# A change to a kernel

A Trainium2 kernel in raw Bass for eight cores. Each change is traced through the code before it is run; then its result is given, and at the end why.

## The inputs

From the reference program:

~~~python
D_MODEL = 1024
BATCH = 1
SEQ = 2048
DEPTH = 1
CONV_WIDTH = D_MODEL
CONV_K = 3
MLA_HEADS = 8
QK_NOPE = 128
QK_ROPE = 64
V_HEAD = 128
Q_LORA = 384
KV_LORA = 256
MLA_WIDTH = MLA_HEADS * V_HEAD
ROPE_THETA = 10000.0
Q_BLOCK = 128
EPS = 1e-6
_SEGMENTS = [CONV_WIDTH, CONV_WIDTH, CONV_WIDTH, CONV_WIDTH,
             Q_LORA, KV_LORA, QK_ROPE, MLA_WIDTH,
             D_MODEL, D_MODEL]
N_IN = int(sum(_SEGMENTS))
SPLIT_POINTS = [int(v) for v in np.cumsum(_SEGMENTS)[:-1]]
kernel_name = "hybrid_conv_mla_gated_merge"
_drawn_inputs = setup_inputs
def setup_inputs(seed: int = 0) -> dict:
    key = jax.random.key(seed)
    ks = jax.random.split(key, 20)
    f32 = jnp.float32
    def w(k, shape, fan_in):
        return jax.random.normal(k, shape, f32) * (fan_in ** -0.5)
    def gain(k, shape):
        return 1.0 + 0.01 * jax.random.normal(k, shape, f32)
    x = jax.random.normal(ks[0], (BATCH, SEQ, D_MODEL), f32)
    c = jax.random.normal(ks[1], (BATCH, D_MODEL), f32)
    positions = jnp.broadcast_to(jnp.arange(SEQ, dtype=jnp.int32)[None, :], (BATCH, SEQ))
    return {
        "x": x,
        "c": c,
        "positions": positions,
        "w_ada": w(ks[2], (DEPTH, D_MODEL, 3 * D_MODEL), D_MODEL) * 0.1,
        "b_ada": 0.01 * jax.random.normal(ks[3], (DEPTH, 3 * D_MODEL), f32),
        "g_pre": gain(ks[4], (DEPTH, D_MODEL)),
        "w_in": w(ks[5], (DEPTH, D_MODEL, N_IN), D_MODEL),
        "conv_w": w(ks[6], (DEPTH, CONV_K, CONV_WIDTH), CONV_K),
        "w_conv_out": w(ks[7], (DEPTH, CONV_WIDTH, D_MODEL), CONV_WIDTH),
        "g_q": gain(ks[8], (DEPTH, Q_LORA)),
        "w_uq": w(ks[9], (DEPTH, Q_LORA, MLA_HEADS * (QK_NOPE + QK_ROPE)), Q_LORA),
        "g_kv": gain(ks[10], (DEPTH, KV_LORA)),
        "w_ukv": w(ks[11], (DEPTH, KV_LORA, MLA_HEADS * (QK_NOPE + V_HEAD)), KV_LORA),
        "w_mla_out": w(ks[12], (DEPTH, MLA_WIDTH, D_MODEL), MLA_WIDTH),
        "w_out": w(ks[13], (DEPTH, D_MODEL, D_MODEL), D_MODEL),
        "g_post": gain(ks[14], (DEPTH, D_MODEL)),
    }
def setup_inputs(seed=0):
    import zlib
    import numpy as np
    out = dict(_drawn_inputs(seed))
    spreads = {}
    factors = {'b_ada': 5.474,
     'g_pre': 8.0,
     'g_q': 22.993,
     'w_uq': 6.15,
     'g_kv': 24.445,
     'w_ukv': 3.416,
     'w_mla_out': 3.444,
     'g_post': 64.0}
    for name, (base, spread) in spreads.items():
        noise = np.random.default_rng([zlib.crc32(name.encode()), seed]).standard_normal(out[name].shape)
        drawn = base * np.exp(spread * noise) if base else spread * noise
        out[name] = __import__('jax').numpy.asarray(drawn.astype(out[name].dtype))
    for name, factor in factors.items():
        out[name] = (out[name] * factor).astype(out[name].dtype)
    return out
~~~

## The kernel

This version passes the check below. Parts that the changes do not touch are left out, as marked.

~~~python
from contextlib import ExitStack
import numpy as np
import concourse.bass as bass
from concourse import mybir
CORES = 8
P = 128
SEQ, D = 2048, 1024
KD = D // P
SB = SEQ // P
RUN = P // CORES
OWN = SB * RUN
TB = OWN // P
# ... lines 13 to 15 left out
EXT = OWN + HALO
EXT_AT = [*range(0, EXT - P, P), EXT - P]
HEADS, NOPE, ROPE, VD = 8, 128, 64, 128
HALF = ROPE // 2
Q_LORA, KV_LORA = 384, 256
KQ, KL = Q_LORA // P, KV_LORA // P
KVW = KV_LORA + ROPE
# ... lines 23 to 26 left out
CH = 512
# ... lines 28 to 44 left out
    for _ in range(n - 1):
# ... lines 46 to 58 left out
UNITS = []
TILES = []
FIRST = 5
# ... lines 62 to 64 left out
GKV_IN, HMASK_IN, INVF_IN = (D, KV_LORA), (D + KV_LORA, HALO), (D + KV_LORA + HALO, HALF)
# ... lines 66 to 69 left out
    at = START_LOADS.index
    when = {(n, k): max(at(("xt", n)), at(("scale", k)) + 1, at(("kw", 2 * k // KD))) for n in range(FIRST) for k in range(KD)}
    return sorted(when, key=lambda p: (when[p], p[0], p[1]))
START_PRODUCTS = start_products()
START_FIRST, START_LAST = {}, {}
for _n, _k in START_PRODUCTS:
# ... lines 76 to 78 left out
W_TILES = []
def _unit(kind, i, tile=None):
    if tile is not None and tile not in W_TILES:
        W_TILES.append(tile)
        TILES.append(tile)
    UNITS.append((kind, i, W_TILES.index(tile) if tile is not None else None))
def _behind(*work):
    EXTRA.setdefault(len(UNITS) - 1, []).append(work)
def _plan():
# ... lines 88 to 94 left out
    for i in range(KD):
        for kind in "vcbz":
# ... lines 97 to 102 left out
            if kind == "z" or (kind == "b" and i % 2):
                TILES.append(("stat", stat))
                stat += 1
        if 1 <= i <= KL + 1:
            _unit("kvb", i - 1)
    for j in range(KD):
        _unit("ga", j, ("w1", w1 + j))
# ... lines 110 to 126 stand in the diff
            _behind("square", 2 * j - 2, 2 * j)
    w1 += KD
    for pair in range(HEADS // 2):
        _unit("q", pair, ("uq", pair))
        if pair == 0:
# ... lines 132 to 138 left out
        if pair in (0, 2):
            _unit("kt", (2 + pair // 2, KL))
    for j in range(KD):
# ... lines 142 to 146 left out
        if j in (1, 2, 4, 5, 7):
            first = {1: 4, 2: 6, 4: 8, 5: 10, 7: 12}[j]
# ... lines 149 to 151 left out
    for j in range(KD):
# ... lines 153 to 155 left out
        if j == 2:
            _behind("high", 3)
            _behind("low", 2)
        if j == 5:
            _behind("low", 3)
        if j in (0, 1, 3, 4):
            _unit("kt", (2 + j // 3, j % 3))
    for first in (0, HEADS // 4):
# ... lines 164 to 169 stand in the diff
TAB_UNITS = range(SB - 5, SB)
W_FINAL = len(W_TILES)
for _t in [("uv", i) for i in range(2)] + [("mo", i) for i in range(KD)] + [("wo", i) for i in range(KD)]:
    W_TILES.append(_t)
    TILES.append(_t)
UNIT_AT = {(kind, i): n for n, (kind, i, _) in enumerate(UNITS)}
# ... lines 176 to 178 left out
for _n, (_, _, _j) in enumerate(UNITS):
    if _j is not None:
        LAST_USE[_j] = _n
N_UNITS = len(UNITS)
# ... lines 183 to 195 left out
for _kind, _i, _ in UNITS:
# ... lines 197 to 203 left out
def latent_columns(i):
    n = ROPE if i == KL else P
    return slice(i * P, i * P + n), slice(i * D, i * D + KD * n), n
F_EARLY = 2
# ... lines 208 to 219 stand in the diff
    GROUPS.append([_keys[i:i + 4] for i in range(0, len(_keys), 4)])
CHUNK_N, BANK_USE = {}, {}
_uses = [0] * 4
for _ch in CHUNKS:
    for _b, _c, _bank, _, _ in _ch:
        CHUNK_N[_b, _c] = len(CHUNK_N)
# ... lines 226 to 230 left out
for _u, _g in enumerate(GROUPS):
    for _i, _keys in enumerate(_g):
        for _b, _, _ in _keys:
# ... lines 234 to 237 left out
for _u, _g in enumerate(GROUPS):
# ... lines 239 to 241 left out
def attention_steps():
    steps = [("scores", -1, i) for i in range(len(CHUNKS[0]))]
    late = []
    for u in range(len(A_UNITS)):
        n_s = len(CHUNKS[u + 1]) if u + 1 < len(A_UNITS) else 0
        done = late
        late = []
        for i in range(max(len(GROUPS[u]) + 1, n_s)):
# ... lines 250 to 253 left out
            if 1 <= i <= len(GROUPS[u]):
                steps.append(("sum", u, i - 1))
                if done:
                    steps.append(("out", u, done.pop(0)))
                late += [b for b, j, _ in GROUPS[u][i - 1] if j == b]
        for b in done:
            steps.append(("out", u, b))
# ... lines 261 to 266 stand in the diff
    if _s[0] == "turn":
        P_LAST[_s[1]] = max(P_LAST.get(_s[1], 0), _n)
def build(nc, xo, xtok, pos, cst, crow, gkv, invf, hmask, wada, xall, xt, w1, kvw, uq, qr, uk, uv, mo, wo, out):
    with ExitStack() as ctx:
        sem = lambda name: ctx.enter_context(nc.semaphore(name))
        sems = lambda name, n: [sem(f"{name}{i}") for i in range(n)]
        psum = ctx.enter_context(nc.psum_tensor("psum", [P, 8, CH], F32))
        base = (nc.sbuf_base + 63) // 64 * 64
        def at(name, kib, shape, dt=F32):
            return nc.alloc_sbuf_tensor_at(name, [P] + list(shape), dt, offset=base + int(kib * 1024))
        ones = at("ones", 0, [P])
        ident = at("ident", 0.5, [P])
# ... lines 279 to 283 left out
        g_col = at("g_col", 1.9375, [KD])
# ... lines 285 to 297 left out
        gg = at("gg", 9.5625, [D])
# ... lines 299 to 304 left out
        R = 13.5625
        raw_a = at("raw", R, [RAW, 1024])
        ol_lo = at("ol_lo", R, [KL, HEADS, OWN], F32R)
# ... lines 308 to 314 left out
        pt_hi = at("pt_hi", R + 16, [3, CH], F32R)
        pt_lo = at("pt_lo", R + 22, [3, CH], F32R)
# ... lines 317 to 330 left out
        ol_hi = at("ol_hi", R, [KL, HEADS, OWN], F32R)
        R += 16
        x_raw = [at(f"x_raw{n}", R + 4 * n, [1024]) for n in range(4)]
        h_hi = at("h_hi", R, [KD, EXT], F32R)
        h_lo = at("h_lo", R + 9, [KD, EXT], F32R)
        kw_lo = at("kw_lo", R + 18, [KD, KVW], F32R)
# ... lines 337 to 360 left out
        kw_hi = at("kw_hi", R + 38, [KD, KVW], F32R)
# ... lines 362 to 367 left out
        y_hi = at("y_hi", R, [KD, OWN], F32R)
        y_lo = at("y_lo", R + 8, [KD, OWN], F32R)
        gate_a = at("gate_a", R + 16, [KD, OWN])
        q_sq = at("q_sq", R + 20, [KQ, OWN])
        pos_i = at("pos_i", R, [TABLE], I32)
        pos_f = at("pos_f", R + 0.125, [TABLE])
        inv_f = at("inv_f", R + 37.75, [HALF])
# ... lines 375 to 381 stand in the diff
        kT_lo = at("kT_lo", R + 16, [KL, SEQ], F32R)
        kn_hi = at("kn_hi", R + 32, [SB, KV_LORA], F32R)
        kn_lo = at("kn_lo", R + 48, [SB, KV_LORA], F32R)
# ... lines 385 to 388 left out
        o_hi = at("o_hi", R + 40, [HEADS, OWN], F32R)
        o_lo = at("o_lo", R + 48, [HEADS, OWN], F32R)
        m_hi = at("m_hi", R + 56, [KD, OWN], F32R)
        m_lo = at("m_lo", R + 64, [KD, OWN], F32R)
# ... lines 393 to 404 left out
        x_in = sems("x_in", FIRST)
# ... lines 406 to 434 left out
        diag_ready = sem("diag_ready")
# ... lines 436 to 438 left out
        whi = sem("whi")
        wlo = sem("wlo")
        wo_used = sem("wo_used")
        kw_hi_r = sem("kw_hi_r")
        kw_lo_r = sem("kw_lo_r")
        p_full = sem("p_full")
# ... lines 445 to 460 left out
        kn_lo_r = sem("kn_lo_r")
# ... lines 462 to 469 left out
        t_free = sems("t_free", 2)
        pt_hi_r = sem("pt_hi_r")
        pv_done = sem("pv_done")
        iv_step = sem("iv_step")
        acc_free = sem("acc_free")
        ol_hi_r = sem("ol_hi_r")
        f_full = sem("f_full")
        f_free = sems("f_free", 8)
        og_hi_r = sem("og_hi_r")
# ... lines 479 to 481 left out
        m_lo_r = sem("m_lo_r")
# ... lines 483 to 491 left out
        def wait_free(eng, n):
            eng.wait_ge(p_free[n % 8], n // 8 + 1)
        def free(ins, n):
            ins.then_inc(p_free[n % 8], 1)
        def unit(*key):
            return UNIT_AT[key]
        def w_split(j):
            if j < W_FINAL:
                slot = (j - FIRST) % RING
                return w_hi[:, slot, :], w_lo[:, slot, :]
            f = j - W_FINAL
            return f_hi[:, f % RING_F, :], f_lo[:, f % RING_F, :]
        def w_buffer_free(eng, j):
# ... lines 505 to 507 left out
            if j < W_FINAL:
                eng.wait_ge(p_full, LAST_USE[j - RING] + 1)
# ... lines 510 to 534 left out
        for n, (kind, i, _) in enumerate(UNITS):
            if kind in ("v", "z", "zz", "kt", "q", "qrt", "qt"):
                ACT_UNITS[n] = len(ACT_UNITS) + 1
        def key_columns(k):
            half = 2 * D
# ... lines 540 to 543 left out
        def _(sp):
# ... lines 545 to 572 left out
            def load_start(t):
# ... lines 574 to 576 left out
                elif kind == "kw":
                    for part in range(KL + 1):
                        _, part_i, width = latent_columns(part)
                        first = part_i.start + i * KD // 2 * width
# ... lines 581 to 638 left out
        def _(pool):
# ... lines 640 to 687 left out
        def _(act):
# ... lines 689 to 739 left out
            def y_high(i):
                act.wait_ge(y_ready, i + 1)
                act.activation(y_hi[:, i, :], y_t[:, i % 2, :], ACT.Copy).then_inc(yhi_r, 1)
            def key_extra(what, first=0, end=0):
# ... lines 744 to 756 left out
                elif what == "high":
                    blocks = slice(4 * first, 4 * first + 4)
                    act.wait_ge(lat_n, 4 * first + 4)
                    act.activation(kn_hi[:, blocks, :], lat[:, blocks, :], ACT.Copy).then_inc(kn_hi_r, 1)
            place = START
            for n, (kind, i, _) in enumerate(UNITS):
# ... lines 763 to 767 left out
                if kind == "qlat":
                    act.wait_ge(p_full, n + 1)
                    act.activation(q_lat[:, i, :], bank(n)[:, 0:OWN], ACT.Copy)
                    free(act.activation(q_sq[:, i, :], bank(n)[:, 0:OWN], ACT.Square), n)
                elif kind == "v":
# ... lines 773 to 775 left out
                    act.wait_ge(p_full, n + 1)
                    if i >= 2:
                        wait_free(act, unit("c", i - 2))
# ... lines 779 to 789 left out
                elif kind in ("z", "zz"):
                    act.wait_ge(p_full, n + 1)
                    if kind == "zz" and i < 2:
                        wait_free(act, unit("z", KD - 2 + i))
                        act.wait_ge(rotated, 2 * TB)
                    elif i >= 2:
                        wait_free(act, unit(kind, i - 2))
# ... lines 797 to 799 left out
                elif kind in ("ga", "gb"):
# ... lines 801 to 805 left out
                    act.wait_ge(p_full, n + 1)
# ... lines 807 to 810 left out
                elif kind == "gg":
                    act.wait_ge(p_full, n + 1)
                    free(act.activation(gg[:, i * CH:(i + 1) * CH], bank(n), ACT.Copy), n)
                elif kind == "kvb":
                    cols, _, width = latent_columns(i)
                    act.wait_ge(p_full, n + 1)
# ... lines 817 to 824 left out
                elif kind == "kt":
# ... lines 826 to 828 left out
                    act.wait_ge(p_full, n + 1)
                    act.activation(dst, bank(n), ACT.Copy).then_inc(u_act, 1)
                elif kind == "q":
                    act.wait_ge(p_full, n + 1)
                    if i == 0:
                        act.wait_ge(wlo, DEEP_LAST - FIRST + 1)
                    act.activation(qd_hi[:, two_heads(i), :], bank(n).rearrange("p (h t) -> p h t", h=2), ACT.Copy).then_inc(u_act, 1)
                elif kind == "qrt":
                    tb, half = i
                    act.wait_ge(p_full, n + 1)
                    act.activation(turned_rows(tb, half), bank(n).rearrange("p (b n) -> p b n", b=8), ACT.Copy).then_inc(u_act, 1)
                elif kind == "qt":
                    pair, a = i
                    act.wait_ge(p_full, n + 1)
# ... lines 843 to 848 left out
            def exponentials(u, first, end):
                for b, c, s_bank, off, w in CHUNKS[u][first:end]:
                    if c == 0:
                        act.wait_ge(nm_ready, b + 1)
                    if off == 0 and u >= 2:
                        act.wait_ge(t_full, P_LAST[u - 2] + 1)
                    act.activation(probs[:, u % 2, off:off + w], psum[:, s_bank, 0:w], ACT.Exp,
                                   bias=neg_max[:, b:b + 1], scale=SCALE,
                                   accum_out=row_sum[:, b, c:c + 1]).then_inc(s_free[s_bank], 1)
            exponentials(0, 0, len(CHUNKS[0]))
            for what, u, i in STEPS:
                if what == "turn":
                    k, g = TURNS[what, u, i], GROUP_N[u, i]
                    w = P * len(GROUPS[u][i])
                    act.wait_ge(t_full, k + 1)
                    if g >= 3:
                        act.wait_ge(pv_done, GROUP_END[g - 3] + 1)
# ... lines 866 to 871 stand in the diff
                    k = TURNS[what, u, i]
                    act.wait_ge(t_full, k + 1)
                    for a in range(KL):
# ... lines 875 to 881 stand in the diff
                act.wait_ge(f_free[h % 4], h // 4 + 1)
                act.activation(o_hi[:, h, :], o_g[:, h, :], ACT.Copy).then_inc(og_hi_r, 1)
            prepare(W_TILES[W_FINAL + 4])
            for n in range(KD):
                prepare(W_TILES[W_FINAL + RING_F + n])
                act.wait_ge(m_ready, n + 1)
                act.activation(m_hi[:, n, :], m_a2[:, n, :], ACT.Copy).then_inc(m_hi_r, 1)
# ... lines 889 to 891 left out
            for tb in range(TB):
                for f in range(2):
# ... lines 894 to 897 left out
                    act.activation(sq_o[:, f, :], psum[:, q, :], ACT.Square, accum_out=o_ss[:, tb, f:f + 1]).then_inc(o_sq_r, 1)
# ... lines 899 to 901 left out
        def _(dve):
            def newton(r, root, mean, step, done):
                dve.reciprocal(r, root).then_inc(step, 1)
                dve.wait_ge(step, done + 1)
                dve.scalar_tensor_tensor(out=root, in0=r, scalar=-0.5, in1=r, op0=ALU.mult, op1=ALU.mult).then_inc(step, 1)
                dve.wait_ge(step, done + 2)
                dve.tensor_tensor(root, root, mean, ALU.mult).then_inc(step, 1)
                dve.wait_ge(step, done + 3)
                dve.scalar_tensor_tensor(out=r, in0=root, scalar=1.5, in1=r, op0=ALU.add, op1=ALU.mult).then_inc(step, 1)
                dve.wait_ge(step, done + 4)
# ... lines 912 to 919 left out
            def prepare(t):
# ... lines 921 to 923 left out
                elif t in W_AT:
# ... lines 925 to 927 left out
                    dve.wait_ge(whi, j - FIRST + 1)
# ... lines 929 to 931 left out
            def tree(half):
                rows = squares[:, half * KD // 2:(half + 1) * KD // 2, :]
                dve.wait_ge(sq_ready, half + 1)
                dve.tensor_tensor(rows[:, 0:2, :], rows[:, 0:2, :], rows[:, 2:4, :], ALU.add).then_inc(sqs_ready, 1)
                dve.wait_ge(sqs_ready, 2 * half + 1)
# ... lines 937 to 940 left out
            def own_root():
                dve.wait_ge(ss_ready, 1)
                dve.tensor_scalar(r_o[:, 0, :], psum[:, R_BANK, 0:len(EXT_AT)], 1.0 / D, EPS, ALU.mult, ALU.add).then_inc(ro_step, 1)
# ... lines 944 to 961 left out
            def key_low(k):
                dve.wait_ge(kw_hi_r, k + 1)
                subtract(dve, kw_lo[:, k, :], kw_s[:, k, :], kw_hi[:, k, :]).then_inc(kw_lo_r, 1)
# ... lines 965 to 981 left out
            def y_low(i):
                dve.wait_ge(yhi_r, i + 1)
                subtract(dve, y_lo[:, i, :], y_t[:, i % 2, :], y_hi[:, i, :]).then_inc(ylo_r, 1)
# ... lines 985 to 1008 left out
            def key_extra(what, first=0, end=0):
                if what == "level":
                    for b in range(first, end):
                        dve.scalar_tensor_tensor(out=lat[:, b, :], in0=lat[:, b, :], scalar=r_tok[:, b:b + 1],
                                                 in1=kv_bias[:, 0:KV_LORA], op0=ALU.mult, op1=ALU.add).then_inc(lat_a, 1)
                elif what == "mean":
                    dve.wait_ge(lat_sq, SB)
                    dve.tensor_scalar(kv_t[:, 0, :], kv_ss[:], 1.0 / KV_LORA, EPS, ALU.mult, ALU.add).then_inc(lt_step, 1)
# ... lines 1017 to 1019 left out
                elif what == "low":
                    blocks = slice(4 * first, 4 * first + 4)
                    dve.wait_ge(kn_hi_r, first + 1)
                    dve.wait_ge(p_full, unit("kt", (first, KL - 1)) + 1)
                    subtract(dve, kn_lo[:, blocks, :], lat[:, blocks, :], kn_hi[:, blocks, :]).then_inc(kn_lo_r, 1)
            place = START
            for n, (kind, i, _) in enumerate(UNITS):
# ... lines 1027 to 1032 left out
                if kind == "v":
# ... lines 1034 to 1048 left out
                    if i >= 2:
                        wait_free(dve, unit("c", i - 2))
                    dve.wait_ge(u_act, ACT_UNITS[n])
                    free(dve.tensor_tensor(v_t[:, i % 2, OWN:EXT], bank(n)[:, OWN:EXT], half_mask[:], ALU.mult), n)
                elif kind == "c":
                    dve.wait_ge(p_full, n + 1)
                    wait_free(dve, unit("v", i))
# ... lines 1056 to 1072 left out
                elif kind == "b":
                    dve.wait_ge(p_full, n + 1)
# ... lines 1075 to 1078 left out
                elif kind == "z":
# ... lines 1080 to 1084 left out
                    wait_free(dve, unit("b", i))
# ... lines 1086 to 1093 left out
                elif kind == "ga" and i == 6:
                    dve.wait_ge(st_root, 1)
                    newton(r_tok[:], st_t[:, 1, :], st_t[:, 0, :], st_step, 1)
                    wait_free(dve, unit("kvb", KL))
                elif kind == "ga" and i == 1:
# ... lines 1099 to 1102 left out
                    dve.tensor_scalar(cos_t[:], cos_t[:], 1.0, None, ALU.add).then_inc(tab_sin, 1)
                    dve.wait_ge(tab_sin, 4)
                    dve.wait_ge(gate_done, KD)
                    dve.tensor_tensor(g_col[:], ada[:, 2 * KD:], consts[:, C_BADA + 2 * KD:C_BADA + 3 * KD],
# ... lines 1107 to 1116 stand in the diff
                    free(dve.tensor_tensor(m_a[:, i, :], x, gate_a[:, i, :], ALU.mult), n)
# ... lines 1118 to 1123 stand in the diff
                    wait_free(dve, n)
                    dve.sem_inc(qs_step, 1)
                elif kind == "kv":
                    if i in TAB_UNITS:
                        first = TAB_UNITS.index(i)
# ... lines 1129 to 1153 left out
                elif kind == "qr":
                    tb, half = i
# ... lines 1156 to 1158 left out
                    dve.wait_ge(p_full, n + 1)
# ... lines 1160 to 1165 left out
                    if half:
                        dve.wait_ge(p_full, unit("qrt", (tb, 0)) + 1)
# ... lines 1168 to 1171 left out
                elif kind == "qrt":
                    tb, half = i
# ... lines 1174 to 1177 left out
                elif kind == "qt":
                    pair, a = i
# ... lines 1180 to 1187 left out
            def row_maximum(u, i):
                b, c, s_bank, _, w = CHUNKS[u][i]
                dve.wait_ge(s_full, CHUNK_N[b, c] + 1)
                dve.tensor_reduce(row_max[:, b, c:c + 1], psum[:, s_bank, 0:w], AX.X, ALU.max).then_inc(mx_step, 1)
# ... lines 1192 to 1202 left out
            def normalise(b):
                for c in range(b // 4 + 1):
                    s_bank, use = BANK_USE[b, c]
                    dve.wait_ge(s_free[s_bank], use + 1)
# ... lines 1207 to 1210 left out
                dve.wait_ge(pv_done, BLOCK_END[b] + 1)
# ... lines 1212 to 1215 left out
            for what, u, i in STEPS:
                if what == "scores":
                    row_maximum(u + 1, i)
                elif what == "turn":
                    k, g = TURNS[what, u, i], GROUP_N[u, i]
                    w = P * len(GROUPS[u][i])
                    dve.wait_ge(pt_hi_r, g + 1)
                    subtract(dve, pt_lo[:, g % 3, 0:w], psum[:, 4 + k % 2, 0:w], pt_hi[:, g % 3, 0:w]).then_inc(t_free[k % 2], 1)
# ... lines 1224 to 1229 left out
                elif what == "out":
                    k = TURNS[what, u, i]
                    dve.wait_ge(ol_hi_r, KL * i + KL)
# ... lines 1233 to 1235 left out
                    ins.then_inc(t_free[k % 2], 1)
            def gated_low(h):
                dve.wait_ge(og_hi_r, h + 1)
                subtract(dve, o_lo[:, h, :], o_g[:, h, :], o_hi[:, h, :]).then_inc(og_lo_r, 1)
            def gated(h):
                dve.wait_ge(f_full, h + 1)
                dve.tensor_tensor(o_g[:, h, :], psum[:, h % 4, 0:OWN], zgate[:, h, :], ALU.mult).then_inc(f_free[h % 4], 1)
# ... lines 1243 to 1250 left out
            def merged_low(n):
                dve.wait_ge(m_hi_r, n + 1)
                subtract(dve, m_lo[:, n, :], m_a2[:, n, :], m_hi[:, n, :]).then_inc(m_lo_r, 1)
            for n in range(KD):
                prepare(W_TILES[W_FINAL + RING_F + n])
                dve.wait_ge(f_full, HEADS + n + 1)
                dve.wait_ge(og_lo_r, HEADS)
                dve.wait_ge(gb_in, 16)
                dve.wait_ge(ma_in, 16)
                dve.tensor_tensor(e_t[:, n, :], psum[:, 4 + n % 4, 0:OWN], gate_b2[:, n, :], ALU.mult).then_inc(f_free[4 + n % 4], 1)
                dve.wait_ge(f_free[4 + n % 4], n // 4 + 1)
# ... lines 1262 to 1268 left out
            for tb in range(TB):
                st = lambda n: o_t[:, tb, n:n + 1]
                def gained(f):
                    half = slice(f * CH, (f + 1) * CH)
                    dve.wait_ge(o_sq_r, 2 * tb + f + 1)
                    dve.tensor_tensor(o_fin[:, tb, half], psum[:, 2 * tb + f, :], gg[:, half], ALU.mult).then_inc(o_gained, 1)
# ... lines 1275 to 1285 left out
                for f in range(2):
                    half = slice(f * CH, (f + 1) * CH)
                    dve.scalar_tensor_tensor(out=o_fin[:, tb, half], in0=o_fin[:, tb, half], scalar=st(2),
# ... lines 1289 to 1298 stand in the diff
                pe.matmul(psum[:, 5 + f, :], ones[0:1, :], rows_in[0:1, f * CH:(f + 1) * CH], start=True, stop=True).then_inc(c_full, 1)
            pe.wait_ge(row_in, 48)
            for a in range(KL):
                first = GKV_IN[0] + a * P
                pe.matmul(psum[:, 7, a:a + 1], rows_in[0:1, first:first + P], ones[0:1, 0:1], start=True, stop=True,
                          skip_group_check=True)
            first = HMASK_IN[0]
# ... lines 1306 to 1314 left out
            def own_roots():
                pe.wait_ge(ro_step, 6)
                for b, first in enumerate(EXT_AT):
                    new = EXT_AT[b - 1] + P - first if b else 0
# ... lines 1319 to 1325 stand in the diff
            for n, k in START_PRODUCTS:
                if k == START_FIRST[n]:
                    pe.wait_ge(x_in[n], 16)
                pe.wait_ge(kw_scaled, k + 1)
                ins = pe.matmul(bank(n)[:, 0:KVW], x_raw[n][:, k * P:(k + 1) * P], kw_s[:, k, :], start=k == START_FIRST[n],
                                stop=k == START_LAST[n])
                if k == START_LAST[n]:
                    ins.then_inc(p_full, 1)
            for n, (kind, i, j) in enumerate(UNITS):
# ... lines 1335 to 1344 left out
                    pe.wait_ge(xr_ready, 2)
                if (kind, i) == ("qlat", 0):
                    pe.wait_ge(hlo_ready, KD)
# ... lines 1348 to 1366 stand in the diff
                        ins = pe.matmul(o[:, 0:OWN], ones[:], q_sq[:, k, :], start=k == 0, stop=k == KQ - 1)
                elif kind == "gg":
                    pe.wait_ge(diag_ready, 3)
                    for k in range(4):
                        ins = pe.matmul(o[:, k * P:(k + 1) * P], ones[:], diag[:, 4 * i + k, :], start=True, stop=True,
                                        skip_group_check=True)
                elif kind == "kvb":
                    _, part_i, width = latent_columns(i)
                    x = kw_raw[:, part_i]
                    pe.wait_ge(bb_ready, 1)
                    for k in range(KD):
                        ins = pe.matmul(o[:, 0:width], b_bc[:, k, :], x[:, k * width:(k + 1) * width], start=k == 0,
# ... lines 1379 to 1385 stand in the diff
                        pe.wait_ge(lat_n, 4 * g + 4)
                    else:
                        pe.wait_ge(key_turned, g + 1)
                    for b in range(4):
                        src = lat[:, 4 * g + b, a * P:(a + 1) * P] if a < KL else k_rope[:, g % 2, b, :]
                        ins = pe.transpose(o[:, b * P:(b + 1) * P], src, ident[:])
# ... lines 1392 to 1397 stand in the diff
                                         (qn_hi[:, k, :], qn_lo[:, k, :]), k == 0, k == KQ - 1)
# ... lines 1399 to 1404 stand in the diff
                elif kind == "qrt":
                    tb, half = i
                    pe.wait_ge(rotated, ROTARY[i] + 1)
                    for h in range(4):
                        ins = pe.transpose(o.rearrange("p (b h r) -> p b h r", h=4, r=RUN)[:, :, h, :], q_rope[tb][:, h, :], ident[:])
# ... lines 1410 to 1423 stand in the diff
                    cols = slice(c * CH, c * CH + w)
                    o = psum[:, s_bank, 0:w]
# ... lines 1426 to 1431 stand in the diff
                    pe.matmul(o, qr_s[:, b].rearrange("p h r -> p (h r)"), kr_lo[:, cols], start=False, stop=False)
                    last = c == b // 4
                    ins = pe.matmul(o, qr_s[:, b].rearrange("p h r -> p (h r)"), kr_hi[:, cols], start=False, stop=not last)
# ... lines 1435 to 1437 left out
                        ins = pe.matmul(o[:, w - P:w], ident_b[:], mask_b[:], start=False, stop=True)
                    ins.then_inc(s_full, 1)
                elif what == "turn":
# ... lines 1441 to 1446 stand in the diff
                            pe.wait_ge(s_free[s_bank], use + 1)
                        ins = pe.transpose(psum[:, 4 + k % 2, m * P:(m + 1) * P], probs[:, u % 2, off:off + P], ident[:])
# ... lines 1449 to 1464 stand in the diff
                    pe.wait_ge(acc_free, i + 1)
                    for a in range(KL):
                        ins = pe.transpose(psum[:, 4 + k % 2, a * P:(a + 1) * P], o_n[:, i % 4, a * P:(a + 1) * P], ident[:])
# ... lines 1468 to 1513 stand in the diff
    import concourse.bacc as _bacc
    from concourse import mybir as _mybir
    from concourse.bass_utils import run_bass_kernel_spmd as _run
# ... lines 1517 to 1559 left out
        at = _np.concatenate([own, _np.maximum(halo, 0)])
# ... lines 1561 to 1580 left out
~~~

## The check

Each version is built for the chip and then run in the instruction-level simulator with its race detector on. The run must end, and the outputs must be finite and agree with the reference within bounds. A version can fail by a data race, a semaphore race, a deadlock, NaN or inf, wrong values, a read of memory that it has not written, or a refusal by the build. The simulator fills memory that was never written with NaN and refuses most reads of bytes that still belong to an earlier tile.

## Change 1, to the kernel above

~~~diff
--- before.py
+++ after.py
@@ -110,17 +110,14 @@
         if stat < SB:
             TILES.append(("stat", stat))
             stat += 1
+        if j in (3, 4, 6, 7):
+            _unit("qrt", (j % 3, j // 6))
         if j in (1, 2, 4, 5):
             _unit("qr", ((j - 1) % 3, j // 4), ("qr", j // 4))
-        if j in (3, 6):
-            for tb in range(TB):
-                _unit("qrt", (tb, j // 6))
     w1 += KD
     for j in range(KD):
         _unit("ya", j, ("w1", w1 + j))
         _behind("level", 2 * j, 2 * j + 2)
-        if j in (5, 6):
-            _unit("gg", j - 5)
         if j in (4, 6):
             _unit("kt", (j // 2 - 2, KL))
         if j >= 1:
@@ -164,6 +161,8 @@
         for a in range(KL):
             for pair in range(first, first + HEADS // 4):
                 _unit("qt", (pair, a), ("uk", pair // 2))
+    for half in range(2):
+        _unit("gg", half)
 _plan()
 M_A_BEHIND, GATE_B_BEHIND = ("w1", KQ + 7 * KD + 1), ("w1", KQ + 6 * KD + 5)
 POS_BEHIND = ("xt", SB - 3)
@@ -208,12 +207,14 @@
 A_UNITS = [[0, 1, 2, 3], [4, 5], [6, 7]] + [[b] for b in range(8, SB)]
 EXP_AHEAD = 2
 CHUNKS, GROUPS = [], []
+_chunks = 0
 for _blocks in A_UNITS:
     _ch, _keys, _off = [], [], 0
     for _b in _blocks:
         for _c in range(_b // 4 + 1):
             _w = min(CH, (_b + 1) * P - _c * CH)
-            _ch.append((_b, _c, len(_ch), _off + _c * CH, _w))
+            _chunks += 1
+            _ch.append((_b, _c, _chunks % 4, _off + _c * CH, _w))
         _keys += [(_b, j, _off + j * P) for j in range(_b + 1)]
         _off += (_b + 1) * P
     CHUNKS.append(_ch)
@@ -261,6 +262,14 @@
         steps.append(("softmax", u, 0))
     return steps + [("out", len(A_UNITS), b) for b in late]
 STEPS = attention_steps()
+EARLY_EXP, EARLY_EXP_TO = {}, {}
+for _u in range(len(A_UNITS) - 1):
+    if len(A_UNITS[_u + 1]) > 1:
+        _blocks = [[n for n, c in enumerate(CHUNKS[_u + 1]) if c[0] == b] for b in A_UNITS[_u + 1][:-1]]
+        for _n in _blocks:
+            if _n[-1] + 1 < len(GROUPS[_u]):
+                EARLY_EXP[_u, _n[-1] + 1] = (_n[0], _n[-1] + 1)
+                EARLY_EXP_TO[_u + 1] = _n[-1] + 1
 TURNS = {s[0:1] + s[1:]: n for n, s in enumerate(x for x in STEPS if x[0] in ("turn", "out"))}
 P_LAST = {}
 for _s, _n in TURNS.items():
@@ -375,7 +384,7 @@
         ang = at("ang", R + 0.25, [TABLE, HALF])
         turns = at("turns", R + 2.5, [TABLE, HALF])
         s_half = at("s_half", R + 35, [TABLE, HALF])
-        diag = at("diag", R + 28, [KD, P])
+        diag = at("diag", R - 6, [KD, P])
         b_bc = at("b_bc", R + 74, [KD, P])
         iota_f = at("iota_f", R + 78, [P])
         kT_hi = at("kT_hi", R, [KL, SEQ], F32R)
@@ -866,6 +875,8 @@
                     act.activation(pt_hi[:, g % 3, 0:w], psum[:, 4 + k % 2, 0:w], ACT.Copy).then_inc(pt_hi_r, 1)
                     if len(A_UNITS[u]) == 1:
                         exponentials(u, i + EXP_AHEAD, i + EXP_AHEAD + 1)
+                    if EARLY_EXP.get((u, i)):
+                        exponentials(u + 1, *EARLY_EXP[u, i])
                     if u == len(A_UNITS) - 1 and 1 <= i <= F_EARLY:
                         prepare(W_TILES[W_FINAL + i - 1])
                 elif what == "out":
@@ -875,7 +886,7 @@
                         act.activation(out_columns(ol_hi, a, i), turned_out(k, a), ACT.Copy,
                                        scale=k_gain[:, a:a + 1]).then_inc(ol_hi_r, 1)
                 elif what == "softmax" and u + 1 < len(A_UNITS):
-                    exponentials(u + 1, 0, EXP_AHEAD if len(A_UNITS[u + 1]) == 1 else len(CHUNKS[u + 1]))
+                    exponentials(u + 1, EARLY_EXP_TO.get(u + 1, 0), EXP_AHEAD if len(A_UNITS[u + 1]) == 1 else len(CHUNKS[u + 1]))
             for f in range(F_EARLY, 4):
                 prepare(W_TILES[W_FINAL + f])
             for h in range(HEADS):
@@ -1107,10 +1118,6 @@
                                       ALU.add).then_inc(diag_ready, 1)
                     dve.wait_ge(diag_ready, 1)
                     dve.tensor_tensor(g_col[:], g_col[:], consts[:, C_GPOST:C_GPOST + KD], ALU.mult).then_inc(diag_ready, 1)
-                    dve.wait_ge(diag_ready, 2)
-                    for k in range(KD):
-                        ins = dve.tensor_scalar(diag[:, k, :], ident[:], g_col[:, k:k + 1], None, ALU.mult)
-                    ins.then_inc(diag_ready, 1)
                 elif kind == "ya":
                     dve.wait_ge(p_full, n + 1)
                     wait_free(dve, unit("ga", i))
@@ -1118,6 +1125,12 @@
                 elif kind == "zz":
                     dve.wait_ge(u_act, ACT_UNITS[n])
                     free(dve.tensor_tensor(zgate[:, i, :], x, sg_t[:, i % 2, :], ALU.mult), n)
+                    if i == KD - 2:
+                        dve.wait_ge(p_full, unit("kt", (SB // 4 - 1, KL)) + 1)
+                        dve.wait_ge(diag_ready, 2)
+                        for k in range(KD):
+                            ins = dve.tensor_scalar(diag[:, k, :], ident[:], g_col[:, k:k + 1], None, ALU.mult)
+                        ins.then_inc(diag_ready, 1)
                 elif kind == "qss":
                     dve.wait_ge(p_full, n + 1)
                     free(dve.tensor_scalar(r_q[:, 0, :], x, 1.0 / Q_LORA, EPS, ALU.mult, ALU.add), n)
@@ -1289,10 +1302,14 @@
                                              in1=x_own[:, tb, half], op0=ALU.mult, op1=ALU.add).then_inc(o_done, 1)
         @blk.tensor
         def _(pe):
+            def highs(out_, a, b, start):
+                pe.matmul(out_, a[0], b[1], start=start, stop=False)
+                pe.matmul(out_, a[0], b[0], start=False, stop=False)
+            def low(out_, a, b, stop):
+                return pe.matmul(out_, a[1], b[0], start=False, stop=stop)
             def passes(out_, a, b, start, stop):
-                pe.matmul(out_, a[0], b[1], start=start, stop=False)
-                pe.matmul(out_, a[1], b[0], start=False, stop=False)
-                return pe.matmul(out_, a[0], b[0], start=False, stop=stop)
+                highs(out_, a, b, start)
+                return low(out_, a, b, stop)
             pe.wait_ge(ready, 6)
             pe.wait_ge(crow_in, 16)
             for f in range(2):
@@ -1319,7 +1336,9 @@
                     ins = pe.matmul(psum[:, R_BANK, R_AT + first + new:R_AT + first + P], ones[:], r_diag[:, b, new:], start=True,
                                     stop=True, skip_group_check=True)
                 ins.then_inc(rb_ready, 1)
-            def split_ready(j):
+            def high_ready(j):
+                pe.wait_ge(whi, j - FIRST + 1)
+            def low_ready(j):
                 pe.wait_ge(wlo, j - FIRST + 1)
             def columns(pair, k, n=P):
                 return tuple(x[:, k * n:(k + 1) * n] for x in pair)
@@ -1348,19 +1367,24 @@
                 if n >= 8:
                     wait_free(pe, n - 8)
                 if j is not None:
-                    split_ready(j)
+                    high_ready(j)
                     w = w_split(j)
                 o = bank(n)
                 if kind in ("qlat", "v", "c", "b", "z", "ga", "zz", "gb"):
                     width = EXT if kind in "vc" else OWN
                     for k in range(KD):
-                        ins = passes(o[:, 0:width], columns(w, k), (h_hi[:, k, 0:width], h_lo[:, k, 0:width]),
-                                     k == 0, k == KD - 1)
+                        highs(o[:, 0:width], columns(w, k), (h_hi[:, k, 0:width], h_lo[:, k, 0:width]), k == 0)
+                    low_ready(j)
+                    for k in range(KD):
+                        ins = low(o[:, 0:width], columns(w, k), (h_hi[:, k, 0:width], h_lo[:, k, 0:width]), k == KD - 1)
                 elif kind == "ya":
                     for k in range(KD):
                         if i == 0:
                             pe.wait_ge(ylo_r, k + 1)
-                        ins = passes(o[:, 0:OWN], columns(w, k), (y_hi[:, k, :], y_lo[:, k, :]), k == 0, k == KD - 1)
+                        highs(o[:, 0:OWN], columns(w, k), (y_hi[:, k, :], y_lo[:, k, :]), k == 0)
+                    low_ready(j)
+                    for k in range(KD):
+                        ins = low(o[:, 0:OWN], columns(w, k), (y_hi[:, k, :], y_lo[:, k, :]), k == KD - 1)
                 elif kind == "qss":
                     for k in range(KQ):
                         wait_free(pe, unit("qlat", k))
@@ -1379,7 +1403,10 @@
                                         stop=k == KD - 1)
                 elif kind == "kv":
                     for k in range(KD):
-                        ins = passes(o[:, 0:KVW], columns(w, k), (kw_hi[:, k, :], kw_lo[:, k, :]), k == 0, k == KD - 1)
+                        highs(o[:, 0:KVW], columns(w, k), (kw_hi[:, k, :], kw_lo[:, k, :]), k == 0)
+                    low_ready(j)
+                    for k in range(KD):
+                        ins = low(o[:, 0:KVW], columns(w, k), (kw_hi[:, k, :], kw_lo[:, k, :]), k == KD - 1)
                 elif kind == "kt":
                     g, a = i
                     if a < KL:
@@ -1392,6 +1419,7 @@
                 elif kind == "q":
                     if i == 0:
                         pe.wait_ge(qn_lo_r, KQ)
+                    low_ready(j)
                     for half in range(2):
                         for k in range(KQ):
                             ins = passes(o[:, half * OWN:(half + 1) * OWN], columns(w, KQ * half + k),
@@ -1399,6 +1427,7 @@
                 elif kind == "qr":
                     tb, _ = i
                     toks = slice(tb * P, (tb + 1) * P)
+                    low_ready(j)
                     for k in range(KQ):
                         ins = passes(o[:, 0:OWN], (qn_hi[:, k, toks], qn_lo[:, k, toks]), columns(w, k, 256), k == 0,
                                      k == KQ - 1)
@@ -1410,14 +1439,17 @@
                 elif kind == "qt":
                     pair, a = i
                     wait_free(pe, unit("q", pair))
+                    low_ready(j)
                     for half in range(2):
                         h = 2 * pair + half
                         ins = passes(o.rearrange("p (b h r) -> p b h r", h=2, r=RUN)[:, :, half, :], columns(w, KL * (h % 4) + a),
                                      (qd_hi[:, h, :], qd_lo[:, h, :]), True, True)
                 ins.then_inc(p_full, 1)
-            for n in range(N_UNITS - 8, N_UNITS):
-                wait_free(pe, n)
-            pe.wait_ge(kn_lo_r, SB // 4)
+            for pair in range(HEADS // 2):
+                for a in range(KL):
+                    wait_free(pe, unit("qt", (pair, a)))
+            def first_use(b):
+                wait_free(pe, N_UNITS - 1 - (N_UNITS - 1 - b) % 8)
             for what, u, i in STEPS:
                 if what == "scores":
                     b, c, s_bank, _, w = CHUNKS[u + 1][i]
@@ -1426,6 +1458,8 @@
                     use = BANK_USE[b, c][1]
                     if use >= 1:
                         pe.wait_ge(s_free[s_bank], use)
+                    else:
+                        first_use(s_bank)
                     for a in range(KL):
                         passes(o, (qt_hi[:, a, b].rearrange("p h r -> p (h r)"), qt_lo[:, a, b].rearrange("p h r -> p (h r)")),
                                (kT_hi[:, a, cols], kT_lo[:, a, cols]), a == 0, False)
@@ -1441,6 +1475,8 @@
                     k = TURNS[what, u, i]
                     if k >= 2:
                         pe.wait_ge(t_free[k % 2], k // 2)
+                    else:
+                        first_use(4 + k)
                     for m, (b, key, off) in enumerate(GROUPS[u][i]):
                         s_bank, use = BANK_USE[b, key // 4]
                         if m == 0 or key % 4 == 0:
@@ -1449,16 +1485,30 @@
                     ins.then_inc(t_full, 1)
                 elif what == "sum":
                     k, g = TURNS["turn", u, i], GROUP_N[u, i]
-                    pe.wait_ge(t_free[k % 2], k // 2 + 1)
                     keys = GROUPS[u][i]
+                    def turned(m):
+                        return tuple(x[:, g % 3, m * P:(m + 1) * P] for x in (pt_hi, pt_lo))
+                    def lows(first, end):
+                        pe.wait_ge(t_free[k % 2], k // 2 + 1)
+                        for m in range(first, end):
+                            b, key, _ = keys[m]
+                            ins = low(psum[:, 6 + b % 2, 0:KV_LORA], turned(m), (kn_hi[:, key, :], kn_lo[:, key, :]), key == b)
+                            if m + 1 == len(keys) or keys[m + 1][0] != b:
+                                ins.then_inc(pv_done, 1)
+                    pe.wait_ge(pt_hi_r, g + 1)
+                    done = 0
                     for m, (b, key, _) in enumerate(keys):
                         if key == 0 and b >= 2:
+                            if m:
+                                lows(done, m)
+                                done = m
                             pe.wait_ge(acc_free, b - 1)
-                        ins = passes(psum[:, 6 + b % 2, 0:KV_LORA],
-                                     (pt_hi[:, g % 3, m * P:(m + 1) * P], pt_lo[:, g % 3, m * P:(m + 1) * P]),
-                                     (kn_hi[:, key, :], kn_lo[:, key, :]), key == 0, key == b)
-                        if m + 1 == len(keys) or keys[m + 1][0] != b:
-                            ins.then_inc(pv_done, 1)
+                        if key == 0 and b < 2:
+                            first_use(6 + b)
+                        if b == key and b % 4 == 0:
+                            pe.wait_ge(kn_lo_r, b // 4 + 1)
+                        highs(psum[:, 6 + b % 2, 0:KV_LORA], turned(m), (kn_hi[:, key, :], kn_lo[:, key, :]), key == 0)
+                    lows(done, len(keys))
                 elif what == "out":
                     k = TURNS[what, u, i]
                     pe.wait_ge(t_free[k % 2], k // 2)
@@ -1468,46 +1518,82 @@
                     ins.then_inc(t_full, 1)
             for s in range(4):
                 pe.wait_ge(s_free[s], SCORE_USES[s])
+            pe.wait_ge(ol_hi_r, KL * SB)
+            for h in range(HEADS // 2):
+                j = W_FINAL
+                low_ready(j)
+                for a in range(KL):
+                    w = columns(w_split(j), KL * h + a)
+                    pe.matmul(psum[:, h, 0:OWN], w[1], ol_hi[:, a, h, :], start=a == 0, stop=False)
+                    pe.matmul(psum[:, h, 0:OWN], w[0], ol_hi[:, a, h, :], start=False, stop=False)
             for s in range(2):
                 pe.wait_ge(t_free[s], (len(TURNS) + 1 - s) // 2)
             pe.wait_ge(acc_free, SB)
-            for h in range(HEADS):
-                j = W_FINAL + h // 4
-                split_ready(j)
-                if h >= 4:
-                    pe.wait_ge(f_free[h % 4], h // 4)
+            for h in range(HEADS // 2):
+                for a in range(KL):
+                    w = columns(w_split(W_FINAL), KL * h + a)
+                    ins = pe.matmul(psum[:, h, 0:OWN], w[0], ol_lo[:, a, h, :], start=False, stop=a == KL - 1)
+                ins.then_inc(f_full, 1)
+            for h in range(HEADS // 2, HEADS):
+                j = W_FINAL + 1
+                low_ready(j)
+                pe.wait_ge(f_free[h % 4], h // 4)
                 for a in range(KL):
                     ins = passes(psum[:, h % 4, 0:OWN], columns(w_split(j), KL * (h % 4) + a),
                                  (ol_hi[:, a, h, :], ol_lo[:, a, h, :]), a == 0, a == KL - 1)
                 ins.then_inc(f_full, 1)
             for n in range(KD):
                 j = W_FINAL + 2 + n
-                split_ready(j)
+                high_ready(j)
                 if n >= 4:
                     pe.wait_ge(f_free[4 + n % 4], n // 4)
-                for k in range(HEADS):
-                    if n == 0:
+                o = psum[:, 4 + n % 4, 0:OWN]
+                if n == 0:
+                    low_ready(j)
+                    for k in range(HEADS):
+                        w = columns(w_split(j), k)
+                        pe.wait_ge(og_hi_r, k + 1)
+                        pe.matmul(o, w[1], o_hi[:, k, :], start=k == 0, stop=False)
+                        pe.matmul(o, w[0], o_hi[:, k, :], start=False, stop=False)
+                    for k in range(HEADS):
                         pe.wait_ge(og_lo_r, k + 1)
-                    ins = passes(psum[:, 4 + n % 4, 0:OWN], columns(w_split(j), k), (o_hi[:, k, :], o_lo[:, k, :]),
-                                 k == 0, k == HEADS - 1)
+                        ins = pe.matmul(o, columns(w_split(j), k)[0], o_lo[:, k, :], start=False, stop=k == HEADS - 1)
+                else:
+                    for k in range(HEADS):
+                        highs(o, columns(w_split(j), k), (o_hi[:, k, :], o_lo[:, k, :]), k == 0)
+                    low_ready(j)
+                    for k in range(HEADS):
+                        ins = low(o, columns(w_split(j), k), (o_hi[:, k, :], o_lo[:, k, :]), k == HEADS - 1)
                 ins.then_inc(f_full, 1)
             for s in range(4):
                 pe.wait_ge(f_free[s], 2)
             late = KD - 3
-            steps = [(k, tb, f) for k in range(late) for tb in range(TB) for f in range(2)]
-            steps += [(k, tb, f) for tb in range(TB - 1) for k in range(late, KD) for f in range(2)]
+            def last_rows(k, tb):
+                return tuple(x[:, k, tb * P:(tb + 1) * P] for x in (m_hi, m_lo))
+            for k in range(late):
+                j = W_FINAL + 2 + KD + k
+                high_ready(j)
+                pe.wait_ge(m_lo_r, k + 1)
+                for tb in range(TB):
+                    for f in range(2):
+                        m, w = last_rows(k, tb), columns(w_split(j), f, CH)
+                        pe.matmul(psum[:, 2 * tb + f, :], m[1], w[0], start=k == 0, stop=False)
+                        pe.matmul(psum[:, 2 * tb + f, :], m[0], w[0], start=False, stop=False)
+                low_ready(j)
+                for tb in range(TB):
+                    for f in range(2):
+                        ins = pe.matmul(psum[:, 2 * tb + f, :], last_rows(k, tb)[0], columns(w_split(j), f, CH)[1], start=False,
+                                        stop=False)
+                ins.then_inc(wo_used, 1)
+            steps = [(k, tb, f) for tb in range(TB - 1) for k in range(late, KD) for f in range(2)]
             steps += [(k, TB - 1, f) for f in range(2) for k in range(late, KD)]
             for k, tb, f in steps:
                 j = W_FINAL + 2 + KD + k
-                split_ready(j)
+                low_ready(j)
                 pe.wait_ge(m_lo_r, k + 1)
-                toks = slice(tb * P, (tb + 1) * P)
-                ins = passes(psum[:, 2 * tb + f, :], (m_hi[:, k, toks], m_lo[:, k, toks]), columns(w_split(j), f, CH),
-                             k == 0, k == KD - 1)
+                ins = passes(psum[:, 2 * tb + f, :], last_rows(k, tb), columns(w_split(j), f, CH), False, k == KD - 1)
                 if k == KD - 1:
                     ins.then_inc(o_full, 1)
-                if k < late and (tb, f) == (TB - 1, 1):
-                    ins.then_inc(wo_used, 1)
 def kernel(x, c, positions, w_ada, b_ada, g_pre, w_in, conv_w, w_conv_out, g_q, w_uq, g_kv, w_ukv,
            w_mla_out, w_out, g_post):
     import numpy as _np
~~~

### Trace

1. The diff, hunk by hunk.
 - Plan: `qrt` units go to j=3,4,6,7, ahead of `qr`; both `gg` units move from `ya` j=5,6 to the end.
 - `CHUNKS`: the score bank becomes `_chunks % 4`, a running count.
 - `EARLY_EXP`, `EARLY_EXP_TO`: new tables, used by ACT in turn and softmax steps.
 - `diag` moves from R+28 to R-6 (8·128·4 = 4 KiB), and its DVE build moves from `ga` 1 to `zz` 6.
 - PE: `passes` is split into `highs` and `low`; `split_ready` into `high_ready` (`whi`) and `low_ready` (`wlo`).
 - PE attention start: the waits on the last eight units and on `kn_lo_r` become qt waits, `first_use`, and staged `kn_lo_r` waits. `sum` waits `pt_hi_r` first and `t_free` later.
 - PE tail: heads 0–3, the merge and the last product are reordered by operand readiness.

2. `qrt` order. The new sequence is ga3, qrt(0,0); ga4, qrt(1,0), qr(0,1); ga5, qr(1,1); ga6, qrt(0,1); ga7, qrt(1,1). Does qr(0,1) overwrite `q_rope[0]` too soon? For `half` the DVE waits `p_full` for `unit("qrt", (tb, 0))`; qrt(0,0) is an earlier unit, and qrt(1,0) precedes qr(1,1). The wait is satisfiable and orders the overwrite. qrt(1,0) needs `rotated`, produced from qr(1,0) at j=2. `qrt` carries no weight tile, so the `W_TILES` order is unchanged.

3. Taking `gg` out of the `ya` loop shifts `_behind` at j=5: `square 8..10` now hangs on ya 5 instead of gg 0. It needs levels up to 10, which were hung on ya 4 and before. The order is sound, and `UNIT_AT` and `ACT_UNITS` are recomputed from the new list.

4. `diag`. The build waits `diag_ready` 2, made at `ga` 1, then raises it to 3; PE `gg` waits 3. The wait on `p_full` for kt(3,KL) is on a unit of q pair 2. Could it be a later unit than zz 6? The `zz` and `gb` loops stand after the q loop, so the transpose comes first in PE order and no cycle forms. The removed build took its own `diag_ready` 2 wait with it, and the new site repeats it.

5. Memory of `diag`. At R+28 it would meet `kT_lo` (R+16 to R+32), which is live by now; R-6 to R-2 avoids that. Which tiles otherwise occupy R-6 to R-2 is in omitted lines. The only printed guard is the kt(3,KL) wait, which fits a buffer read by the last `k_rope` transpose. If a tile written at the qt units lay there, the data would be spoiled; no printed line shows one. This stays open, as a risk only.

6. Bank rotation. Unit 0 takes banks 1,2,3,0; unit 1 takes 1,2,3,0. A chunk's predecessor in its bank is always four chunks earlier. Block 8 has three chunks: for block 9, chunk i follows block 8 chunk i-1, and chunk 0 follows unit 2's last chunk. For blocks 13–15, chunk i follows chunk i of the previous block, whose exponential is issued at turn i-2 or in softmax. Scores (u+1,i) therefore never wait on an exponential that needs those scores. `BANK_USE` and `s_free` both follow chunk order, so the counts agree.

7. Early exponentials. Unit 0 has 10 keys, so three groups; block 4 has chunks 0,1, giving `EARLY_EXP[0,2]=(0,2)` and softmax (2,4). Unit 1 has 11 keys, again three groups, giving (0,2) for block 6. Later units have one block and are excluded. Does ACT at turn (0,2) wait for a maximum the DVE has not reached? Scores (1,0) and (1,1) are earlier steps on PE and DVE, and the DVE turn needs only `pt_hi_r`, incremented before this exponential. For unit 2, `off == 0` waits for unit 0's last turn. No chunk is done twice or skipped.

8. Attention start. The old last eight units were exactly the eight qt units; all eight are still waited for. `first_use(b)` yields the last n ≡ b mod 8. It covers banks 0–3 at use 0, 4 and 5 at k=0,1, and 6 and 7 at blocks 0 and 1. A `gg` bank under ACT's read is thus not rewritten early, so the PSUM bank collision the Trainium skill's PSUM page describes is kept out.

9. `kn_lo`. Could a key block be read before its split? Key b with b%4==0 is first read at block b, where `kn_lo_r` ≥ b//4+1 is awaited before `highs`; keys 1–3, 5–7 and so on follow. `kn_lo` is derived from `kn_hi`, so both are covered.

10. `sum`, group 0: keys (0,0),(1,0),(1,1),(2,0). Highs open bank 6, then 7, then 7 again. At (2,0), `lows(0,3)` closes blocks 0 and 1 and raises `pv_done` twice; then `acc_free` ≥ 1, highs in bank 6, and `lows(3,4)` raises it once more. Total three, the old count and order. Does the bank 6 restart clear an open group? No: block 0's low finished before it, and block 1 is in bank 7. For a middle single block, group keys 4–7 run highs then lows with start only at key 0 and stop only at key==b. `pt_lo` is guarded by `t_free` inside `lows`; `pt_hi` reuse waits for `pv_done`, which follows the lows.

11. Weight splits. With a = weights, `highs` reads only `w_hi`, and `w_lo` is read after `low_ready`. q, qr and qt call `low_ready` before their passes. `ya` 0 keeps `ylo_r` k+1. Slot reuse waits on `p_full` after the last low, so no slot is rewritten under a read.

12. Tail, heads 0–3: `s_free` totals and `ol_hi_r` ≥ 32 come before the `ol_hi` products in banks 0–3; `t_free` and `acc_free` come before `ol_lo`. Tile `W_FINAL` is prepared by ACT at the last unit's turn 1; DVE's matching place is omitted. `f_full` still rises once per head. Each bank holds one open group, so interleaving four heads clears nothing.

13. Merge n=0 reads `o_hi` after `og_hi_r` and `o_lo` after `og_lo_r`; its weights passed `low_ready`. Last product: k=0..4 first reads `m_lo`/`m_hi` after `m_lo_r`, then `w_lo` after `low_ready`; `wo_used` rises once per k, five times as before. Remaining steps pass start False, stop at k=7: tb 0 for k=5..7, then tb 1 per half. Every product occurs once.

14. Weighing. No printed line gives a cycle, a missing wait or a wrong count. The riskiest new access is `diag` at R-6, where the kt(3,KL) wait is the guard on the earlier contents and the rest of the map is unseen; next is the split `sum`, closed by `lows(done, m)` before `acc_free`. The forecast is a pass.

Verdict before the run: it passes the check (chance of passing: 83 in 100).

### Result

The version passed the check. It also gave the right result on a Trainium2 chip.

## Why change 1 passed

A near version deadlocked:

~~~text
DeadlockException: Deadlock detected!
simulate(): machine quiescent with 45 timeline(s) still parked — deadlock:
  core 0 I-1320: parked on SemWait { wait: SyncWait { sync_type: semaphore, id: 208, ant_name: Some("t_full"), wait_mode: sem_ge_imm, wait_value: Some(3), wait_reg: None }, receive_overhead_ns: 8 }
  core 0 I-2430: parked on SemWait { wait: SyncWait { sync_type: semaphore, id: 212, ant_name: Some("pv_done"), wait_mode: sem_ge_imm, wait_value: Some(1), wait_reg: None }, receive_overhead_ns: 7 }
[cut]
~~~

From that version to this one:

~~~diff
--- before.py
+++ after.py
@@ -1489,7 +1489,18 @@
                     def turned(m):
                         return tuple(x[:, g % 3, m * P:(m + 1) * P] for x in (pt_hi, pt_lo))
+                    def lows(first, end):
+                        pe.wait_ge(t_free[k % 2], k // 2 + 1)
+                        for m in range(first, end):
+                            b, key, _ = keys[m]
+                            ins = low(psum[:, 6 + b % 2, 0:KV_LORA], turned(m), (kn_hi[:, key, :], kn_lo[:, key, :]), key == b)
+                            if m + 1 == len(keys) or keys[m + 1][0] != b:
+                                ins.then_inc(pv_done, 1)
                     pe.wait_ge(pt_hi_r, g + 1)
+                    done = 0
                     for m, (b, key, _) in enumerate(keys):
                         if key == 0 and b >= 2:
+                            if m:
+                                lows(done, m)
+                                done = m
                             pe.wait_ge(acc_free, b - 1)
                         if key == 0 and b < 2:
@@ -1498,9 +1509,5 @@
                             pe.wait_ge(kn_lo_r, b // 4 + 1)
                         highs(psum[:, 6 + b % 2, 0:KV_LORA], turned(m), (kn_hi[:, key, :], kn_lo[:, key, :]), key == 0)
-                    pe.wait_ge(t_free[k % 2], k // 2 + 1)
-                    for m, (b, key, _) in enumerate(keys):
-                        ins = low(psum[:, 6 + b % 2, 0:KV_LORA], turned(m), (kn_hi[:, key, :], kn_lo[:, key, :]), key == b)
-                        if m + 1 == len(keys) or keys[m + 1][0] != b:
-                            ins.then_inc(pv_done, 1)
+                    lows(done, len(keys))
                 elif what == "out":
                     k = TURNS[what, u, i]
~~~

The place most easily broken is the `sum` step for group 0, whose keys are (0,0),(1,0),(1,1),(2,0). Block 2 reuses block 0's bank, 6 + b % 2 = 6, so its first product waits for `acc_free` ≥ 1.

In the DVE code, `normalise(0)` waits for `pv_done` ≥ 1 before block 0's accumulator can be handed on. The line that raises `acc_free` is left out. `pv_done` for block 0 is raised only by its last `low` product.

The near version placed all highs first and every `low` after the loop, so PE stood at `pe.wait_ge(acc_free, b - 1)` while the `pv_done` increment that `acc_free` depends on lay behind it on its own queue. The message fits: one timeline is parked on `pv_done` 1. Another is parked on `t_full` 3, likely ACT's third turn, whose transposes PE never issues. The PE wait itself is not in the shown part.

`lows(done, m)` ahead of that wait closes blocks 0 and 1 and raises `pv_done` twice. Before the change, `passes` finished each key in turn, so block 0 was complete before (2,0). The deciding rule comes from the code: a PE wait must not need an increment placed later on PE's queue. Only group 0 holds both a block b − 2 and the start of block b.

The trace in hindsight. Step 10 decides it: it runs group 0 by hand, puts `lows(0,3)` before `acc_free` ≥ 1 and counts `pv_done` as two, then three, which the code confirms. It does not spell out that `acc_free` needs `normalise(0)`, hence `pv_done` 1.



Step 5 rested on the left-out memory map, and step 4's placing of the `zz` and `gb` loops on left-out plan lines. Step 12 left DVE's `prepare` places open. The pass settles in the simulator that `diag` at R − 6 meets no live tile and that these waits are met; the separate chip run gave the right result.

To carry over. When fused matmul passes are split so that completions move after a loop, check each wait inside the loop for a count that depends on a completion now behind it on the same queue, especially where one group spans two blocks sharing an accumulator bank.
